# A change to a kernel

A Trainium2 kernel in raw Bass. Each change is traced through the code before it is run; then its result is given, and at the end why.

## The inputs

From the reference program:

~~~python
D_MODEL = 1024
BATCH = 1
SEQ = 512
DEPTH = 2
GRID_W = 64
CTX_LEN = 256
N_MIXERS = 4
HEAD_DIM = 64
ROPE_THETA = 10000.0
Q_BLOCK = 128
NORM_EPS = 1e-6
NEG_INF = -1e30
DA_HEADS = D_MODEL // (2 * HEAD_DIM)
DA_V_DIM = 2 * HEAD_DIM
SWA_HEADS = D_MODEL // HEAD_DIM
SWA_KV_HEADS = 4
SWA_WINDOW = 128
GA_HEADS = D_MODEL // HEAD_DIM
GA_KV_HEADS = 4
NA_HEADS = D_MODEL // HEAD_DIM
NA_ROWS = 8
NA_COLS = 16
N_GROUPS = 4
EXPERTS_PER_GROUP = 8
N_EXPERTS = N_GROUPS * EXPERTS_PER_GROUP
TOP_K = 2
D_EXPERT = D_MODEL // 2
MOE_BLOCK = 128
DEPTH_2 = 1
N_MIX_HEADS = D_MODEL // HEAD_DIM
HEADS_PER_MIXER = N_MIX_HEADS // 4
GROUP_WIDTH = HEADS_PER_MIXER * HEAD_DIM
MOBA_BLOCK = 256
MOBA_TOPK = 3
MLA_Q_RANK = D_MODEL // 4
MLA_KV_RANK = D_MODEL // 8
MLA_NOPE = HEAD_DIM
MLA_ROPE = HEAD_DIM // 2
MLA_V = HEAD_DIM
DILATED_BRANCHES = ((128, 1), (512, 4), (2048, 16))
SWA_KV_HEADS_2 = 2
SWA_KV_WIDTH = SWA_KV_HEADS_2 * HEAD_DIM
D_FF = 4 * D_MODEL
EPS = 1e-6
NEG = -1e30
def setup_inputs(seed=0):
    out = dict(first_inputs(seed))
    for name, value in second_inputs(seed + 1).items():
        if name != "x":
            out[name + "_2"] = value
    return out
def setup_inputs(seed=0):
    import zlib
    import numpy as np
    out = dict(_drawn_inputs(seed))
    spreads = {}
    factors = {'norm1_g': 5.55,
     'norm2_g': 3.397,
     'a_subln_g': 3.884,
     'b_sink': 8.0,
     'moe_router_g_b': 4.532,
     'moe_router_e_b': 7.262,
     'attn_norm_g_2': 2.968,
     'moba_q_g_2': 8.0,
     'moba_k_g_2': 8.0,
     'mla_qlat_g_2': 8.0,
     'mla_kvlat_g_2': 6.88,
     'mla_q_g_2': 8.0,
     'mla_k_g_2': 8.0,
     'dil_q_g_2': 8.0,
     'dil_k_g_2': 8.0,
     'swa_q_g_2': 8.0,
     'swa_k_g_2': 8.0,
     'group_out_g_2': 3.757,
     'mlp_norm_g_2': 3.669,
     'swa_sinks_2': 64.0}
    for name, (base, spread) in spreads.items():
        noise = np.random.default_rng([zlib.crc32(name.encode()), seed]).standard_normal(out[name].shape)
        drawn = base * np.exp(spread * noise) if base else spread * noise
        out[name] = jnp.asarray(drawn.astype(out[name].dtype))
    for name, factor in factors.items():
        out[name] = (out[name] * factor).astype(out[name].dtype)
    return out
~~~

## The kernel

This version passes the check below. Parts that the changes do not touch are left out, as marked.

~~~python
import math
from contextlib import ExitStack
import numpy as np
import concourse.bass as bass
from concourse import mybir
F32 = mybir.dt.float32
I32 = mybir.dt.int32
ALU = mybir.AluOpType
ACT = mybir.ActivationFunctionType
AX = mybir.AxisListType
P = 128
D = 1024
KD = D // P
SEQ, CTX = 512, 256
TX, TC = SEQ // P, CTX // P
NT = TX + TC
HD = 64
NH = D // HD
HALVES = (slice(0, HD), slice(HD, P))
NCHUNK = 512
# ... lines 21 to 35 left out
    both = np.stack([np.concatenate([cos, cos], -1), np.concatenate([-sin, sin], -1)])
# ... lines 37 to 75 left out
    rows = np.arange(NT * P).reshape(NT, P).T
# ... lines 77 to 110 left out
def rsqrt_mean(v, link, out, std, ss, tmp, scale, std_ready=None, gain=1.0):
# ... lines 112 to 129 left out
    heads, width = src.shape[1], src.shape[2]
    pairs = width // (2 * half)
    link(nc.vector.tensor_tensor(out, src, middle(cos, heads), ALU.mult))
    for side in range(2):
# ... lines 134 to 147 left out
    first = KD * SUMMED_GROUPS[0]
# ... lines 149 to 158 left out
def enter_layer_0(nc, e, h_t, q_t, k_t, v, row, stored, next_loads):
    columns = (4, 0, 1, 2, 3, 5)
    groups, width = MOD_GROUPS, 4 * NCHUNK
# ... lines 162 to 170 left out
    after = [range(due[x - 1] if x else KD, due[x]) for x in range(n_spots)]
# ... lines 172 to 176 left out
    ring, w_ring = 3, 2
    ahead = 4
    stats = [slice(0, 4), slice(4, NT)]
    with Phase(nc, "qkv0") as ph:
# ... lines 181 to 188 left out
        mul = ph.sb("mul", [P, 2, KD])
        eps = ph.sb("eps", [P, 1])
        ss, std, rstd, tmp = (ph.sb(x, [P, NT]) for x in ("ss", "std", "rstd", "tmp"))
        w = ph.sb("w", [P, w_ring, KD, NCHUNK])
        rope = ph.sb("rope", [P, 2, SEQ])
        both = ph.sb("both", [P, halves])
# ... lines 195 to 214 left out
        def block_of(i, side, half):
            if i < pairs:
                t, _, one, two = heads_of_pair(i)
                return t[:, (one, two)[side], half * halves:(half + 1) * halves]
            n0 = NCHUNK + 2 * P * side
            return v[:, i - pairs + blocks * half, n0:n0 + 2 * P]
        def weights_of(i, side, k0):
            if i >= pairs:
                return w[:, 1, k0:k0 + 4, 2 * P * side:2 * P * (side + 1)]
            n0 = (i % 2 + 2 * side) * P
# ... lines 225 to 233 left out
        x_in = [ph.sem(f"x_in{t}") for t in range(NT // 2)]
# ... lines 235 to 242 left out
        def _(sp):
            w_view = e["a_w_qkv"][0].rearrange("(k p) n -> p k n", p=P)
            def load_slice(z):
# ... lines 246 to 255 left out
                if g == 0:
                    u, side = k // 2, k % 2
                    n0 = side * D + u * 2 * P
# ... lines 259 to 261 left out
                n0 = g % 3 * width
                sp.dma_start(mod_w[:, mod_slot(z), :], src[:, k, n0:n0 + width]).then_inc(
                    mod_in[mod_slot(z)], 16)
            def load_bias(g):
                if g >= 2:
                    sp.wait_ge(s["rows_done"], g - 1)
                for j in range(4):
                    n0 = g % 3 * width + j * NCHUNK
# ... lines 270 to 290 left out
            def store_rows(g):
                sp.wait_ge(s["rows_done"], g + 1)
                of = 1 if g in SUMMED_GROUPS else 2
                for j in range(4):
                    n0 = g * width + j * NCHUNK
# ... lines 296 to 343 left out
        def _(pe):
# ... lines 345 to 460 left out
            def product(i, x):
                a, b = PRODUCTS[x]
                columns = weights_of(i, a // 2, 4 * (a % 2)) if a < 4 else weight_sum(i, a - 4)
# ... lines 464 to 520 left out
        def _(dve):
# ... lines 522 to 565 left out
                v_.tensor_scalar(x_hat[:, t % 2, :], e["res"][:, t, :], rstd[:, t:t + 1], None,
                                 ALU.mult).then_inc(s["hat_done"], 1)
            def inverse_roots(part):
                cols = stats[part]
# ... lines 570 to 656 left out
            def rotate(i):
                t, _, one, two = heads_of_pair(i)
# ... lines 659 to 695 left out
        def _(act):
# ... lines 697 to 705 left out
            def root(part):
                cols = stats[part]
# ... lines 708 to 774 left out
        ss, root, part = (ph.sb(x, [P, 8]) for x in ("ss", "root", "part"))
# ... lines 776 to 987 left out
def window_attention(nc, e, q_t, k_t, v, o_t, sinks, masks, tables_in, p, next_loads):
# ... lines 989 to 1007 left out
    first = [0]
    for parts in batches:
        first.append(first[-1] + len(parts))
    with Phase(nc, "swa") as ph:
# ... lines 1012 to 1016 left out
        sq, n_g, add = (ph.sb(x, [P, D]) for x in ("sq", "n_g", "add"))
# ... lines 1018 to 1110 left out
        def _(dve):
# ... lines 1112 to 1142 left out
            def add_products(i, c):
# ... lines 1144 to 1149 left out
                cols = slice(c * NCHUNK, (c + 1) * NCHUNK)
                dst = e["res"][:, TC + i, cols]
                v_.tensor_tensor(p["part"], acc[:], p["gate"][:, cols], ALU.mult).then_inc(s["taken"], 1)
                dve.wait_ge(s["taken"], j + 1)
                v_.tensor_tensor(dst, dst, p["part"], ALU.add).then_inc(s["added"], 1)
# ... lines 1155 to 1165 left out
            link(v_.scalar_tensor_tensor(p["mul"][:], p["mul"][:], 1.0, n_g[:], ALU.add, ALU.mult))
# ... lines 1167 to 1218 left out
def finish_out_1(nc, e, o_t, q_t, k_t, logits, ring, p):
    last = TX - 1
    with Phase(nc, "out1") as ph:
        n_rstd, n_tmp = ph.sb("n_rstd", [P, TX]), ph.sb("n_tmp", [P, TX])
# ... lines 1223 to 1282 left out
        def _(dve):
# ... lines 1284 to 1292 left out
            def add_products(c):
                cols = slice(c * NCHUNK, (c + 1) * NCHUNK)
                dst = e["res"][:, TC + last, cols]
                dve.wait_ge(s["mm_done"], c + 1)
                link(v.tensor_tensor(p["part"], acc[c][:], p["gate"][:, cols], ALU.mult))
                v.tensor_tensor(dst, dst, p["part"], ALU.add).then_inc(s["added"], 1)
# ... lines 1299 to 1302 left out
            some, one = slice(0, last), slice(last, TX)
# ... lines 1304 to 1319 left out
        def _(act):
# ... lines 1321 to 1327 left out
            def square(c):
                cols = slice(c * NCHUNK, (c + 1) * NCHUNK)
# ... lines 1330 to 1344 left out
def load_out_weights(sp, w_dram, w, loaded, first=0):
    view = w_dram.rearrange("(k p) n -> p k n", p=P)
    for c in range(2):
        for half in range(2):
# ... lines 1349 to 1353 left out
def project_out(nc, e, name, o, tiles, heads, gain, gain_scale, w_dram, gate, norm_gain, shift_scale,
# ... lines 1355 to 1357 left out
    with Phase(nc, name) as ph:
# ... lines 1359 to 1367 left out
        first = 1 if ready else 0
        place = ready["order"] if quarter else range(nt)
        o_t = None if gain is None else ph.sb("o_t", [P, 2, KD, P])
        gates = ph.sb("gates", [P, len(vecs), D]) if vecs else None
# ... lines 1372 to 1375 left out
        ss, std, rstd, tmp = (ph.sb(x, [P, nt, hh]) for x in ("ss", "std", "rstd", "tmp"))
        n_ss, n_std, n_rstd, n_tmp = (ph.sb(x, [P, nt]) for x in ("n_ss", "n_std", "n_rstd", "n_tmp"))
        part = ph.sb("part", [P, NCHUNK])
        n_g = ph.sb("n_g", [P, D])
        mul, add = (ph.sb(x, [P, len(vecs), D]) if vecs else None for x in ("mul", "add"))
# ... lines 1381 to 1398 left out
        side = lambda t: 0 if t >= TC else 1
# ... lines 1400 to 1446 left out
        def _(act):
# ... lines 1448 to 1465 left out
            def copy_o(i):
                for half in range(2):
# ... lines 1468 to 1470 left out
                    nc.scalar.copy(o_t[:, i % 2, 4 * half:4 * half + 4, :],
                                   tp[half][:]).then_inc(s["tp_read"], 1)
            def copy_h(i):
                for half in range(2):
# ... lines 1475 to 1481 left out
                    nc.scalar.copy(dst, n_tp[half][:]).then_inc(s["n_tp_read"], 1)
            def square_and_root(i):
                act.wait_ge(s["added"], 2 * i + 2)
                nc.scalar.activation(n_sq[:], e["res"][:, tiles[i], :], ACT.Square,
                                     accum_out=n_ss[:, i:i + 1]).then_inc(s["n_sq_done"], 1)
# ... lines 1487 to 1508 left out
        def _(dve):
# ... lines 1510 to 1535 left out
            def add_products(i):
                for c in range(2):
# ... lines 1538 to 1540 left out
                    cols = slice(c * NCHUNK, (c + 1) * NCHUNK)
                    dst = e["res"][:, tiles[i], cols]
# ... lines 1543 to 1550 left out
            def normalise_tile(i):
                t = tiles[i]
                dve.wait_ge(s["n_sq_done"], i + 1)
                one = slice(i, i + 1)
# ... lines 1555 to 1561 left out
                if not vecs:
                    v.scalar_tensor_tensor(out, e["res"][:, t, :], n_rstd[:, one], n_g[:], ALU.mult,
                                           ALU.mult).then_inc(s["h_done"], 1)
# ... lines 1565 to 1571 left out
                v.tensor_tensor(out, out, add_by_k[side(t)], ALU.add).then_inc(s["h_done"], 1)
# ... lines 1573 to 1594 left out
        def _(pe):
            def turn_o(i):
                pe.wait_ge(s["o_done"], i + 1)
                for half in range(2):
                    if i >= 1:
                        pe.wait_ge(s["tp_read"], 2 * i - 1 + half)
# ... lines 1601 to 1605 left out
            def products(i, c):
                if gain is not None:
                    pe.wait_ge(s["tp_read"], 2 * i + 2)
# ... lines 1609 to 1619 left out
            def turn_h(i):
                pe.wait_ge(s["h_done"], i + 1)
                for half in range(2):
                    if i >= 1:
                        pe.wait_ge(s["n_tp_read"], 2 * i - 1 + half)
# ... lines 1625 to 1629 left out
            def route_tile(i):
# ... lines 1631 to 1634 left out
                pe.wait_ge(s["n_tp_read"], 2 * i + 2)
# ... lines 1636 to 1661 left out
def route(nc, e, layer, tiles, logits, r, ring):
    nt = len(tiles)
    with Phase(nc, f"route{layer}") as ph:
        before, lanes, rowid, half, rev = (e[x] for x in ("before", "lanes", "rowid", "half", "rev"))
# ... lines 1666 to 1668 left out
        both = ph.sb("both", [P, nt + 1, NE])
# ... lines 1670 to 1675 left out
        spare = ph.ps("spare", [P, P])
# ... lines 1677 to 1755 left out
RING = 3
ROOT_GUESS = float(0x5f3759df)
def weight_ring(nc, layer, early_down):
    sems = lambda name: [nc.alloc_semaphore(f"moe{layer}_{name}{b}") for b in range(RING)]
    one = lambda name: nc.alloc_semaphore(f"moe{layer}_{name}")
# ... lines 1761 to 1767 stand in the diff
        nc.sbuf_tensor(f"moe{ring['layer']}_{name}{b}", shape, F32, side="right"))
def add_first_slot(nc, ring):
    for name in ("wg", "wu", "wd"):
# ... lines 1771 to 1775 left out
def add_last_results(nc, ring):
    for name, shape, dt in (("y", [P, NCHUNK], F32), ("hit", [P, P], F32), ("share", [P, 1], F32),
                            ("y_idx", [P, 1], I32)):
        ring[name] = ring["second"].enter_context(
            nc.sbuf_tensor(f"moe{ring['layer']}_last_{name}", shape, dt, side="right"))
def add_other_slots(nc, ring):
# ... lines 1782 to 1786 left out
    ring["xg"] = [ring["scope"].enter_context(
        nc.sbuf_tensor(f"moe{ring['layer']}_xg{b}", [P, D // 2], F32, side="right")) for b in range(2)]
def gather_tokens(nc, e, ring, b, places, last_token):
    token_halves = e["h_dram"].rearrange("r (h d) -> (r h) d", h=2)
    nc.gpsimd.indirect_dma_start(
        ring["xg"][b][:], None, token_halves, bass.IndirectOffsetOnAxis(ap=places, axis=0),
        bounds_check=last_token, oob_is_err=False).then_inc(ring["x_in"][b], 16)
# ... lines 1794 to 1796 left out
def next_chunks(ring, widths):
    parts = [ring["wg"][0], ring["wu"][0], ring["wd"][0], ring["wg"][2], ring["wu"][2]]
    return [flat(part)[:, 0:KD * n].rearrange("p (k n) -> p k n", k=KD)
# ... lines 1800 to 1808 stand in the diff
    rows = e["y_dram"].rearrange("r (h d) -> (r h) d", h=2)
    nc.gpsimd.indirect_dma_start(
        rows, bass.IndirectOffsetOnAxis(ap=ring["y_idx"][:], axis=0), ring["y"][:], None,
        bounds_check=rows.shape[0] - 1, oob_is_err=False).then_inc(ring["last_out"], 16)
def load_expert(sp, e, ring, b, x):
    load_gate(sp, e, ring["layer"], ring, b, x)
    load_up(sp, e, ring["layer"], ring, b, x)
    load_down(sp, e, ring["layer"], ring, b, x)
def load_gate(sp, e, layer, ring, b, x):
    rows = e["moe_w_gate"][layer].rearrange("x (p c k) n -> x p (c k n)", c=2, k=4)
    src = rows[x] if isinstance(x, int) else rows[bass.ds(x, 1)].rearrange("o p n -> (o p) n")
    sp.dma_start(ring["wg"][b][:].rearrange("p c k n -> p (c k n)"), src).then_inc(ring["g_in"][b], 16)
def load_up(sp, e, layer, ring, b, x):
    rows = e["moe_w_up"][layer].rearrange("x (p c k) n -> x p (c k n)", c=2, k=4)
    src = rows[x] if isinstance(x, int) else rows[bass.ds(x, 1)].rearrange("o p n -> (o p) n")
    sp.dma_start(ring["wu"][b][:].rearrange("p c k n -> p (c k n)"), src).then_inc(ring["u_in"][b], 16)
def load_down(sp, e, layer, ring, b, x):
# ... lines 1826 to 1831 stand in the diff
    sp.dma_start(next_chunks(ring, widths)[c], part).then_inc(ring["next_in"][c], 16)
def enter_1_loads(e, ring, sp):
    (mul, add), (gates, rest) = ([x[:, i] for i in range(2)] for x in next_vectors(ring))
    sp.dma_start(rest[:, 0, :], bcast_rows(e["norm1_g"][1])).then_inc(ring["vec_in"][0], 16)
    for x in range(2):
        shift, scale = norm_vectors(e, 1, 0)(x)
        sp.dma_start(mul[:, x, :], bcast_rows(scale)).then_inc(ring["vec_in"][x], 16)
# ... lines 1839 to 1843 left out
def while_left(eng, nx, n, one):
# ... lines 1845 to 1848 left out
def experts(nc, e, layer, tiles, r, ring, head, next_loads):
# ... lines 1850 to 1852 left out
    last = NE - 1
    extra_slot, extra_fill = [2, 0], [last // RING + 1, last // RING + 2]
    last_slot, last_fill = last % RING, last // RING + 1
# ... lines 1856 to 1858 left out
    with Phase(nc, f"moe{layer}") as ph:
        wg, wu, wd = ring["wg"], ring["wu"], ring["wd"]
        xg, x_in = ring["xg"], ring["x_in"]
# ... lines 1862 to 1874 left out
        first, more = (ph.sb(x, [P, 2, nt]) for x in ("first", "more"))
# ... lines 1876 to 1886 left out
        down = [ph.ps(f"down{b}", [P, NCHUNK]) for b in range(2)]
        x_slots = h_tp[:, 2:4, 0:nx]
        x_idx_l, xg_l, xg_t_l = ph.sb("x_idx_l", [P, 1], I32), ring["y"], ph.sb("xg_t_l", [P, 4, 2, TB])
# ... lines 1890 to 1900 stand in the diff
        block = ph.block()
# ... lines 1902 to 1907 left out
        def _(sp):
            def refill(done, b, x):
                sp.wait_ge(s["gated"], done)
                load_gate(sp, e, layer, ring, b, x)
# ... lines 1912 to 1918 stand in the diff
            load_down(sp, e, layer, ring, held, held)
# ... lines 1920 to 1927 left out
                    refill(last - 1 + 2 * i2 + b, extra_slot[b], x)
# ... lines 1929 to 1934 stand in the diff
            next_loads(e, ring, sp)
        @block.gpsimd
        def _(pool):
# ... lines 1938 to 1945 left out
            def gather_last():
                nc.gpsimd.tensor_copy(x_idx_l[:], r["index"][:, 0, last:last + 1]).then_inc(
                    s["idx_l_done"], 1)
                pool.wait_ge(s["idx_l_done"], 1)
# ... lines 1950 to 1992 left out
            pool.sem_inc(s["landed"], 1)
            pool.wait_ge(y_out[1], 16 * (NE // 2 - 1 + (n + 1) // 2))
            pool.sem_inc(s["landed"], 1)
            pool.wait_ge(x_in[0], 16 * (NE // 2 + 1 + (n + 1) // 2))
            pool.wait_ge(x_in[1], 16 * (NE // 2 + (n + 1) // 2))
            pool.wait_ge(x_in_l, 16)
            pool.sem_inc(s["landed"], 1)
        @block.tensor
        def _(pe):
# ... lines 2002 to 2005 left out
            def turn_last():
# ... lines 2007 to 2010 left out
                tr.then_inc(s["turned_l"], 1)
# ... lines 2012 to 2020 left out
            def collect_extra():
                pe.wait_ge(s["x_tables_done"], 2)
                pe.wait_ge(s["read_h"], 2)
                for j in range(2 * nt):
                    a, i = j // nt, j % nt
                    for side in range(2):
                        mm = nc.tensor.matmul(x_slots[HALVES[side]], lane[:, a, i, :],
# ... lines 2028 to 2030 left out
            def one_block(i, b, turn, spare, z, fill, collected=True, turned_last=True):
                pe.wait_ge(ring["g_in"][z], 16 * fill)
                pe.wait_ge(s["read_x"], i + 1)
                if spare:
                    pe.wait_ge(s["hid_done"], i - 1)
                expand(gate, wg[z], b, s["gated"], xg_t[b])
                pe.wait_ge(ring["u_in"][z], 16 * fill)
                expand(up, wu[z], b, s["upped"], xg_t[b])
                pe.wait_ge(x_in[1 - b], 16 * (turn + 1 + b))
                if turned_last:
# ... lines 2041 to 2047 stand in the diff
                for k in range(2):
                    tr = nc.tensor.transpose(h_tp[:, k, :], hid[:, k:HF:2], e["ident"][:])
                tr.then_inc(s["turned_h"], 1)
                pe.wait_ge(ring["d_in"][z], 16 * fill)
# ... lines 2052 to 2059 stand in the diff
                                                  start=(k, h) == (0, 0), stop=(k, h) == (1, 1))
                mm.then_inc(s["downed"], 1)
            busy_array(nc, e, down[1], 16)
            pe.wait_ge(x_in[0], 16)
# ... lines 2064 to 2080 left out
            pe.wait_ge(s["read_l"], 1)
            pe.wait_ge(s["hid_done"], i)
            pe.wait_ge(ring["g_in"][last_slot], 16 * last_fill)
# ... lines 2084 to 2093 stand in the diff
                act.wait_ge(s["turned_x"], i + 1)
                nc.scalar.copy(xg_t[b][:].rearrange("p k c n -> p k (c n)"), x_tp[:]).then_inc(
                    s["read_x"], 1)
            def one_block(i, b, spare, more=True):
                act.wait_ge(s["gated"], i + 1)
                if spare:
# ... lines 2100 to 2108 left out
            for i in range(last):
                one_block(i, i % 2, i >= 1)
                if i == 2:
                    act.wait_ge(s["turned_l"], 1)
                    nc.scalar.copy(xg_t_l[:].rearrange("p k c n -> p k (c n)"), x_tp[:]).then_inc(
                        s["read_l"], 1)
# ... lines 2115 to 2117 left out
                for j in range(2):
                    one_block(last + 2 * i2 + j, (last + j) % 2, True)
            while_left(act, nx, n, two_extra)
            i = last + (n + 1) // 2 * 2
            one_block(i, last % 2, True, False)
            act.wait_ge(s["downed"], i + 1)
            nc.scalar.copy(ring["y"][:], down[last % 2][:]).then_inc(s["y_l_done"], 1)
            nc.scalar.activation(root_table[:], e["half"], ACT.Sqrt)
        @block.vector
        def _(dve):
            v = nc.vector
            link = Chain(dve, s["x_step"])
            def token_weights():
                group, one = chosen[:, 0], chosen[:, 1]
                link(v.tensor_reduce(group, r["tg"][:], AX.X, ALU.add))
                link(v.reciprocal(group, group))
                link(v.tensor_scalar(one, r["gap"][:], 1.0, None, ALU.add))
                link(v.reciprocal(one, one))
                link(v.tensor_tensor(r["weight"][:, 0, 0:nt], one, group, ALU.mult))
# ... lines 2137 to 2145 left out
                link(v.tensor_tensor(ring["share"][:], own[:, 0], own[:, 1], ALU.add))
            def last_hits():
                link(v.tensor_copy(token[:, 0:1], r["index"][:, 0, last:last + 1]))
                link(v.tensor_tensor(token[:, 0:1], token[:, 0:1], e["half"][:], ALU.subtract))
                link(v.tensor_scalar(token[:, 0:1], token[:, 0:1], BIG, 0.5, ALU.add, ALU.mult))
                link(v.tensor_scalar(token[:, 0:1], token[:, 0:1], float(-head * P), None, ALU.add))
                v.tensor_scalar(ring["hit"][:], iota, token[:, 0:1], None, ALU.is_equal).then_inc(
# ... lines 2153 to 2208 left out
            def one_block(i, b, spare):
# ... lines 2210 to 2220 left out
                dve.wait_ge(s["downed"], i + 1)
                if spare:
                    dve.wait_ge(s["y_free"], i - 1)
                nc.vector.tensor_copy(y[b][:], down[b][:]).then_inc(s["y_done"], 1)
# ... lines 2225 to 2244 left out
            link(v.reciprocal(sig[:], sig[:]))
            link(v.tensor_tensor(sig[:], sig[:], gate[b][:, 0:HF], ALU.mult))
# ... lines 2247 to 2265 stand in the diff
    return lambda v: (mod_part(e, layer, part)(v), mod_part(e, layer, part + 1)(v))
def routing_tables(nc, stack, scope, layer, nt):
# ... lines 2268 to 2275 left out
def layer_0(nc, e, stack):
# ... lines 2277 to 2281 left out
    with sb("a_buffer", [P, NT * D], F32) as buffer:
        h_t = buffer[:].rearrange("p (k n) -> p k n", k=KD)
        o = buffer[:].rearrange("p (t d) -> p t d", t=NT)
        with sb("a_q", [P, 8, NT * P], F32) as q_t, sb("a_k", [P, 8, NT * P], F32) as k_t, \
# ... lines 2286 to 2289 left out
            def lam_load(sp):
                sp.dma_start(lam_v[:].rearrange("p a d -> p (a d)"),
                             e["a_lam"][0].rearrange("a d -> (a d)").partition_broadcast(P)).then_inc(
# ... lines 2293 to 2314 left out
def enter_layer_1(nc, e, r, ring, h_t, q_t, k_t, v_t, next_loads):
    tiles = [*range(TC, NT), *range(TC)]
    items = [(i, c) for i, t in enumerate(tiles) for c in ([0, 1, 2] if t >= TC else [2])]
    first = [next(j for j, it in enumerate(items) if it[0] == i) for i in range(NT)] + [len(items)]
    side = lambda t: 0 if t >= TC else 1
    with Phase(nc, "qkv1") as ph:
        w = next_chunks(ring, [NCHUNK] * 3)
        (mul, add), (gates, rest) = ([x[:, i] for i in range(2)] for x in next_vectors(ring))
# ... lines 2323 to 2326 left out
        ys = ph.sb("ys", [P, 2, D])
        h, sq = (ph.sb(x, [P, D]) for x in ("h", "sq"))
        eps = ph.sb("eps", [P, 1])
        ss, std, rstd, tmp = (ph.sb(x, [P, NT]) for x in ("ss", "std", "rstd", "tmp"))
# ... lines 2331 to 2341 left out
        def _(sp):
# ... lines 2343 to 2346 left out
            sp.wait_ge(ring["last_out"], 16)
            sp.dma_start(ys[:], src[tiles[1]]).then_inc(s["y_in"], 16)
            sp.dma_start(gates[:, 0, :], bcast_rows(mod_part(e, 0, 5)(0))).then_inc(s["gates_in"], 16)
            load_chunk(sp, ring, e["b_w_qkv"][0], [NCHUNK] * 3, 2)
            sp.dma_start(gates[:, 1, :], bcast_rows(mod_part(e, 0, 5)(1))).then_inc(s["gates_c_in"], 16)
            for i in range(2, NT):
                sp.wait_ge(s["combined"], i - 1)
                sp.dma_start(ys[:], src[tiles[i]]).then_inc(s["y_in"], 16)
            next_loads(sp)
        @block.scalar
        def _(act):
# ... lines 2358 to 2360 left out
                nc.scalar.activation(sq[:], e["res"][:, tiles[i], :], ACT.Square,
                                     accum_out=ss[:, i:i + 1]).then_inc(s["sq_done"], 1)
# ... lines 2363 to 2365 left out
            def copy_h(i):
                t = tiles[i]
                for half in range(2):
                    act.wait_ge(s["n_tp_done"], 2 * i + half + 1)
                    nc.scalar.copy(h_t[:, 4 * half:4 * half + 4, t * P:(t + 1) * P],
                                   n_tp[half][:]).then_inc(s["n_tp_read"], 1)
            def copy_heads(j):
# ... lines 2373 to 2378 left out
                else:
                    cols = slice((t - TC) * P, (t - TC + 1) * P)
                    nc.scalar.activation(q_t[:, 4 * c:4 * c + 4, cols], tp[j % 2][:], ACT.Copy,
                                         scale=-0.125).then_inc(s["tp_read"], 1)
# ... lines 2383 to 2395 left out
        def _(dve):
# ... lines 2397 to 2399 left out
            def combine(i):
# ... lines 2401 to 2405 left out
                link(v.tensor_tensor(a, a, gates[:, side(t), :], ALU.mult))
                v.tensor_tensor(res, res, a, ALU.add).then_inc(s["combined"], 1)
            def norm(i):
                t, one = tiles[i], slice(i, i + 1)
                x = side(t)
                if i in (0, TX):
                    dve.wait_ge(ring["vec_in"][x], 16 * (3 - x))
                    link(v.scalar_tensor_tensor(mul[:, x, :], mul[:, x, :], 1.0, g, ALU.add, ALU.mult))
                dve.wait_ge(s["sq_done"], i + 1)
                rsqrt_mean(v, link, rstd[:, one], std[:, one], ss[:, one], tmp[:, one], 1.0 / D,
# ... lines 2416 to 2424 stand in the diff
                dve.wait_ge(s["mm_done"], j + 1)
# ... lines 2426 to 2428 left out
                src = acc[j % 3][:].rearrange("p (h d) -> p h d", d=HD)
# ... lines 2430 to 2436 left out
                one, keys = twice[:, :, 0, :], src[:, 0:4, :]
# ... lines 2438 to 2442 left out
                v.tensor_copy(v_t[:, t, :], acc[j % 3][:, 4 * HD:8 * HD]).then_inc(s["acc_read"], 1)
            norm(0)
            for i in range(NT):
                mine = list(range(first[i], first[i + 1]))
                if i == 0:
                    dve.wait_ge(s["gates_in"], 16)
# ... lines 2449 to 2459 left out
                    rotate(j)
# ... lines 2461 to 2468 stand in the diff
                        k = 4 * half + q
# ... lines 2470 to 2472 left out
            def turn_heads_of(j):
                pe.wait_ge(s["acc_read"], j + 1)
                if j >= 2:
                    pe.wait_ge(s["tp_read"], j - 1)
# ... lines 2477 to 2484 left out
            for j, (i, c) in enumerate(items):
# ... lines 2486 to 2496 stand in the diff
                if j == first[i + 1] - 1 and i + 1 < NT:
# ... lines 2498 to 2555 left out
def enter_block_2(nc, e, r, ring, buffer, hh, mq, mk, mv, m_gains, m_line):
    chunks = [(n0, min(NCHUNK, QKV2 - n0)) for n0 in range(0, QKV2, NCHUNK)]
    n_chunks = len(chunks)
    ys = buffer[:, 0:2 * D].rearrange("p (a d) -> p a d", a=2)
    h, gates = buffer[:, 2 * D:3 * D], buffer[:, 3 * D:4 * D]
    with Phase(nc, "in2") as ph:
# ... lines 2562 to 2566 left out
        n_ss, n_std, n_rstd, n_tmp = (ph.sb(x, [P, 2, TX]) for x in ("n_ss", "n_std", "n_rstd", "n_tmp"))
        ss, std, rstd, tmp = (ph.sb(x, [P, TX, 24]) for x in ("ss", "std", "rstd", "tmp"))
# ... lines 2569 to 2602 left out
        def _(sp):
# ... lines 2604 to 2606 left out
            sp.wait_ge(ring["last_out"], 16)
            sp.dma_start(ys, src[TC + 1]).then_inc(s["y_in"], 16)
            sp.dma_start(gates, bcast_rows(mod_part(e, 1, 5)(0))).then_inc(s["gates_in"], 16)
# ... lines 2610 to 2623 left out
            for i in range(2, TX):
                sp.wait_ge(s["combined"], i - 1)
                sp.dma_start(ys, src[TC + i]).then_inc(s["y_in"], 16)
        @block.scalar
        def _(act):
# ... lines 2629 to 2670 left out
            def copy_hh(i, c):
                n0, width = chunks[c]
                j = i * n_chunks + c
                act.wait_ge(s["mm_done"], j + 1)
                nc.scalar.copy(hh[:, i, n0:n0 + width], acc[j % 3][:, 0:width]).then_inc(s["hh_read"], 1)
# ... lines 2676 to 2715 left out
        def _(dve):
# ... lines 2717 to 2727 left out
            def inverse_root(kind, i):
                z, one = (0 if kind == "final" else 1), slice(i, i + 1)
                dve.wait_ge(s["n_sq_done"], n_place[kind, i] + 1)
                rsqrt_mean(v, link, n_rstd[:, z, one], n_std[:, z, one], n_ss[:, z, one],
                           n_tmp[:, z, one], 1.0 / D,
                           lambda: dve.wait_ge(s["std_done"], roots[kind, i]))
            def first_norms():
                res, first, second = e["res"][:, TC, :], n_rstd[:, 0, 0:1], n_ss[:, 1, 0:1]
                v.tensor_tensor(h, res, gf, ALU.mult).then_inc(s["gained"], 1)
                inverse_root("final", 0)
                dve.wait_ge(s["n_sq_done"], n_place["norm", 0] + 1)
                link(v.tensor_scalar(second, second, first, first, ALU.mult, ALU.mult))
# ... lines 2740 to 2746 stand in the diff
                inverse_root("final", i)
                v.scalar_tensor_tensor(res, res, n_rstd[:, 0, one], gf, ALU.mult,
# ... lines 2749 to 2752 left out
                v.scalar_tensor_tensor(h, res, n_rstd[:, 1, one], g, ALU.mult,
                                       ALU.mult).then_inc(s["h_done"], 1)
# ... lines 2755 to 2791 left out
            def keys_and_values(i):
# ... lines 2793 to 2797 left out
                v.tensor_copy(mv[:, i, :, :], both[:, :, HD:P]).then_inc(s["kv_read"], 1)
# ... lines 2799 to 2813 left out
            dve.wait_ge(s["gates_in"], 16)
# ... lines 2815 to 2828 left out
                if 2 <= i < TX:
                    mla_scaled(i - 2)
# ... lines 2831 to 2838 stand in the diff
                        k = 4 * half + q
                        tr = nc.tensor.transpose(tp[half][:, q, :], h[:, k * P:(k + 1) * P],
                                                 e["ident"][:])
                    tr.then_inc(s["tp_done"], 1)
            def products(i, c):
                n0, width = chunks[c]
# ... lines 2845 to 2855 stand in the diff
                mm.then_inc(s["mm_done"], 1)
            def turn_latents(i):
# ... lines 2858 to 2907 left out
def turn_heads(nc, e, hh, mq, mk, q_t, k_t, gains, line, next_loads):
    with Phase(nc, "turn2") as ph:
        left = slice(2, TX)
        sq = ph.sb("sq", [P, 2, TX - 2, 4, QK])
        ss, std, rstd, tms = (ph.sb(x, [P, 2, TX - 2, 4]) for x in ("ss", "std", "rstd", "tms"))
# ... lines 2913 to 2956 left out
        def _(dve):
# ... lines 2958 to 2960 left out
            for c in range(2):
                v.tensor_copy(dk[:, :, c:4:2, :], heads_of(hh[:, :, 2208:2336], HD)).then_inc(
# ... lines 2963 to 2995 left out
def causal_attention(nc, e, q_t, k_t, hh, mv, o, sinks, masks, sinks_in, masks_in, gain, next_loads):
# ... lines 2997 to 3014 left out
    first = [0]
    for parts in batches:
        first.append(first[-1] + len(parts))
    with Phase(nc, "att2") as ph:
# ... lines 3019 to 3024 left out
        ss, root, part = (ph.sb(x, [P, 4]) for x in ("ss", "root", "part"))
# ... lines 3026 to 3082 left out
        def _(dve):
# ... lines 3084 to 3104 left out
            def finish(x):
# ... lines 3106 to 3111 left out
                v.tensor_tensor(dst, out[x % 2][:], inner(tot, HD), ALU.mult).then_inc(
# ... lines 3113 to 3182 left out
MLP_GROUPS = 8
SIDE = FF // 2
# ... lines 3185 to 3191 left out
def load_step(sp, e, w, loaded, n):
    part = w[mlp_slot(n)]
    for side in range(2):
        if n < UP_STEPS:
            n0 = side * SIDE + n * 2 * P
# ... lines 3197 to 3211 left out
def mlp(nc, e, h, w, buffer, loaded):
    pairs = 2 * UP_STEPS
    last = MLP_GROUPS - 1
    half = SEQ // 2
    with Phase(nc, "mlp") as ph:
# ... lines 3217 to 3227 left out
        down = lambda d: (d // MLP_GROUPS, d % MLP_GROUPS)
        bank = lambda q, x: acc[(x + 7 * q) % 8]
# ... lines 3230 to 3238 left out
        def _(sp):
# ... lines 3240 to 3243 left out
            for q in range(2):
                for x, (t, c) in enumerate([(q, 0), (q + 2, 1), (q, 1), (q + 2, 0)]):
                    cols = slice(c * NCHUNK, (c + 1) * NCHUNK)
# ... lines 3247 to 3531 left out
    e["res"] = nc.alloc_sbuf_tensor("res", [P, NT, D], F32).ap()
# ... lines 3533 to 3571 left out
~~~

## The check

Each version is built for the chip and then run in the instruction-level simulator with its race detector on. The run must end, and the outputs must be finite and agree with the reference within bounds. A version can fail by a data race, a semaphore race, a deadlock, NaN or inf, wrong values, a read of memory that it has not written, or a refusal by the build. The simulator fills memory that was never written with NaN and refuses most reads of bytes that still belong to an earlier tile.

## Change 1, to the kernel above

~~~diff
--- before.py
+++ after.py
@@ -1761,7 +1761,8 @@
     return dict(first=ExitStack(), second=ExitStack(), scope=ExitStack(), layer=layer, early_down=early_down, wg={}, wu={},
                 wd={}, g_in=sems("g_in"), u_in=sems("u_in"), d_in=sems("d_in"),
                 next_in=[one(f"next_in{c}") for c in range(5)], vec_in=[one(f"vec_in{x}") for x in range(2)],
-                x_in=[one(f"x_in{b}") for b in range(2)], last_out=one("last_out"))
+                x_in=[one(f"x_in{b}") for b in range(2)], last_out=one("last_out"),
+                tail_in=one("tail_in"))
 def add_part(nc, ring, scope, name, b):
     shape = [P, FE // P, D] if name == "wd" else [P, 2, 4, FE]
     ring[name][b] = ring[scope].enter_context(
@@ -1800,9 +1801,9 @@
             for part, n in zip(parts, widths)]
 def next_vectors(ring):
     return [flat(ring[name][2]).rearrange("p (v x d) -> p v x d", v=2, x=2) for name in ("wg", "wu")]
-def last_part(nc, ring, out):
+def last_part(nc, ring, y, out):
     for half in range(2):
-        mm = nc.tensor.matmul(out[half], ring["hit"][HALVES[half], :], ring["y"][HALVES[half], :],
+        mm = nc.tensor.matmul(out[half], ring["hit"][HALVES[half], :], y[HALVES[half], :],
                               start=True, stop=True)
     return mm
 def scatter_last(nc, e, ring):
@@ -1826,6 +1827,11 @@
     rows = e["moe_w_down"][layer].rearrange("x (p h k) n -> x p (h k n)", h=2, k=2)
     src = rows[x] if isinstance(x, int) else rows[bass.ds(x, 1)].rearrange("o p n -> (o p) n")
     sp.dma_start(ring["wd"][b][:].rearrange("p a n -> p (a n)"), src).then_inc(ring["d_in"][b], 16)
+def load_down_in_halves(sp, e, layer, ring, b, x):
+    rows = e["moe_w_down"][layer].rearrange("x (p h k) n -> x p h (k n)", h=2, k=2)
+    for half, landed in enumerate((ring["d_in"][b], ring["tail_in"])):
+        part = ring["wd"][b][:, 2 * half:2 * half + 2, :]
+        sp.dma_start(part.rearrange("p a n -> p (a n)"), rows[x][:, half]).then_inc(landed, 16)
 def load_chunk(sp, ring, w, widths, c):
     n0 = sum(widths[:c])
     part = w.rearrange("(k p) n -> p k n", p=P)[:, :, n0:n0 + widths[c]]
@@ -1890,11 +1896,12 @@
         root_table = ph.sb("root_table", [P, 1])
         hits, token = ph.sb("hits", [P, 2, nt]), ph.sb("token", [P, 1])
         tail = flat(ring["wd"][2]).rearrange("p (v d) -> p v d", v=4)
-        ys, gates, gated_share = tail[:, 0:2, :], tail[:, 2, :], tail[:, 3, :]
+        ys, gates = tail[:, 0:2, :], tail[:, 2, :]
+        gates_by_half, gated_y = tail[:, 3, 0:NCHUNK], tail[:, 3, NCHUNK:]
         part = [gate[0][:], up[0][:]]
         names = ("y_free idx_done turned_x read_x gated upped expd hid_done indexed landed "
                  "turned_h read_h downed y_done step x_step x_tables_done x_slots_done x_read x_ready "
-                 "idx_l_done turned_l read_l hits_done y_l_done part_done gates_in ys_in")
+                 "idx_l_done turned_l read_l hits_done y_l_done gated_done part_done gates_in ys_in")
         s = {x: ph.sem(x) for x in names.split()}
         x_in_l = nc.alloc_semaphore(f"moe{layer}_x_in_l")
         y_out = [nc.alloc_semaphore(f"moe{layer}_y_out{b}") for b in range(2)]
@@ -1912,7 +1919,10 @@
                 sp.wait_ge(s["upped"], done)
                 load_up(sp, e, layer, ring, b, x)
                 sp.wait_ge(s["downed"], done)
-                load_down(sp, e, layer, ring, b, x)
+                if isinstance(x, int) and x == last:
+                    load_down_in_halves(sp, e, layer, ring, b, x)
+                else:
+                    load_down(sp, e, layer, ring, b, x)
             for b in range(2):
                 sp.wait_ge(x_in[b], 16)
             held = 1 if ring["early_down"] else 2
@@ -1929,6 +1939,10 @@
             while_left(sp, nx, n, two_extra)
             sp.wait_ge(s["downed"], last + (n + 1) // 2 * 2)
             sp.dma_start(gates, bcast_rows(mod_part(e, layer, 5)(0))).then_inc(s["gates_in"], 16)
+            for half in range(2):
+                columns = mod_part(e, layer, 5)(0)[half * NCHUNK:(half + 1) * NCHUNK]
+                sp.dma_start(gates_by_half[HALVES[half], :], columns.partition_broadcast(HD)).then_inc(
+                    s["gates_in"], 16)
             sp.wait_ge(s["landed"], 2)
             rows = e["y_dram"].rearrange("(a t p) d -> t p a d", a=2, p=P)
             sp.dma_start(ys, rows[head]).then_inc(s["ys_in"], 16)
@@ -2041,7 +2055,7 @@
                     pe.wait_ge(s["read_l"], 1)
                 turn_x(1 - b)
                 contract(i, b, spare, z, fill, collected)
-            def contract(i, b, spare, z, fill, collected):
+            def contract(i, b, spare, z, fill, collected, by_halves=False):
                 pe.wait_ge(s["hid_done"], i + 1)
                 if collected:
                     pe.wait_ge(s["x_read"], 1)
@@ -2052,8 +2066,10 @@
                 pe.wait_ge(s["read_h"], i + 1)
                 if spare:
                     pe.wait_ge(s["y_done"], i - 1)
-                for k in range(2):
-                    for h in range(2):
+                for h in range(2):
+                    if h and by_halves:
+                        pe.wait_ge(ring["tail_in"], 16)
+                    for k in range(2):
                         for c in range(2):
                             mm = nc.tensor.matmul(down[b][halves[c], :], hid_t[:, k, h, :],
                                                   wd[z][:, 2 * h + k, c * NCHUNK:(c + 1) * NCHUNK],
@@ -2084,10 +2100,10 @@
             expand(gate, wg[last_slot], b, s["gated"], xg_t_l)
             pe.wait_ge(ring["u_in"][last_slot], 16 * last_fill)
             expand(up, wu[last_slot], b, s["upped"], xg_t_l)
-            contract(i, b, True, last_slot, last_fill, True)
+            contract(i, b, True, last_slot, last_fill, True, True)
             pe.wait_ge(s["hits_done"], 1)
-            pe.wait_ge(s["y_l_done"], 1)
-            last_part(nc, ring, part).then_inc(s["part_done"], 1)
+            pe.wait_ge(s["gated_done"], 1)
+            last_part(nc, ring, gated_y, part).then_inc(s["part_done"], 1)
         @block.scalar
         def _(act):
             def read_x(i, b):
@@ -2247,19 +2263,20 @@
             dve.wait_ge(s["upped"], i + 1)
             v.tensor_tensor(hid[:], sig[:], up[b][:, 0:HF], ALU.mult).then_inc(s["hid_done"], 1)
             res, one = e["res"][:, head, :], slice(head_tile, head_tile + 1)
-            dve.wait_ge(s["gates_in"], 16)
-            link(v.tensor_scalar(gated_share, gates, ring["share"][:], None, ALU.mult))
+            dve.wait_ge(s["gates_in"], 48)
             dve.wait_ge(s["ys_in"], 16)
             link(v.tensor_scalar(ys[:, 0, :], ys[:, 0, :], r["weight"][:, 0, one], None, ALU.mult))
             link(v.scalar_tensor_tensor(ys[:, 0, :], ys[:, 1, :], r["weight"][:, 1, one], ys[:, 0, :],
                                         ALU.mult, ALU.add))
             link(v.tensor_tensor(ys[:, 0, :], ys[:, 0, :], gates, ALU.mult))
             link(v.tensor_tensor(res, res, ys[:, 0, :], ALU.add))
+            dve.wait_ge(s["downed"], i + 1)
+            v.tensor_tensor(gated_y, down[b][:], gates_by_half, ALU.mult).then_inc(s["gated_done"], 1)
             dve.wait_ge(s["part_done"], 1)
             for half in range(2):
                 cols = slice(half * NCHUNK, (half + 1) * NCHUNK)
-                link(v.tensor_tensor(ys[:, 0, cols], part[half], gated_share[:, cols], ALU.mult))
-                link(v.tensor_tensor(res[:, cols], res[:, cols], ys[:, 0, cols], ALU.add))
+                link(v.scalar_tensor_tensor(res[:, cols], part[half], ring["share"][:], res[:, cols], ALU.mult,
+                                            ALU.add))
 def mod_part(e, layer, part):
     return lambda v: e["mod_dram"][v, (layer * 6 + part) * D:(layer * 6 + part + 1) * D]
 def norm_vectors(e, layer, part):
@@ -2416,9 +2433,12 @@
                            lambda: dve.wait_ge(s["std_done"], i + 1))
                 if i:
                     dve.wait_ge(s["n_tp_done"], 2 * i)
-                link(v.scalar_tensor_tensor(h[:], e["res"][:, t, :], rstd[:, one],
-                                            mul[:, side(t), :], ALU.mult, ALU.mult))
-                v.tensor_tensor(h[:], h[:], add[:, side(t), :], ALU.add).then_inc(s["h_done"], 1)
+                width = D if i else NCHUNK
+                for n0 in range(0, D, width):
+                    cols = slice(n0, n0 + width)
+                    link(v.scalar_tensor_tensor(h[:, cols], e["res"][:, t, cols], rstd[:, one],
+                                                mul[:, x, cols], ALU.mult, ALU.mult))
+                    v.tensor_tensor(h[:, cols], h[:, cols], add[:, x, cols], ALU.add).then_inc(s["h_done"], 1)
             def rotate(j):
                 i, c = items[j]
                 t = tiles[i]
@@ -2461,8 +2481,8 @@
         @block.tensor
         def _(pe):
             def turn_h(i):
-                pe.wait_ge(s["h_done"], i + 1)
                 for half in range(2):
+                    pe.wait_ge(s["h_done"], i + 2 if i else 1 + half)
                     if i >= 1:
                         pe.wait_ge(s["n_tp_read"], 2 * i - 1 + half)
                     for q in range(4):
@@ -2486,11 +2506,13 @@
                 t = tiles[i]
                 if i == 0:
                     pe.wait_ge(ring["next_in"][c], 16)
-                if j == first[i]:
+                if j == first[i] and i:
                     pe.wait_ge(s["n_tp_read"], 2 * i + 2)
                 if j >= 3:
                     pe.wait_ge(s["acc_read"], j - 2)
                 for k in range(KD):
+                    if j == 0 and k % 4 == 0:
+                        pe.wait_ge(s["n_tp_read"], 1 + k // 4)
                     mm = nc.tensor.matmul(acc[j % 3][:], h_t[:, k, t * P:(t + 1) * P], w[c][:, k, :],
                                           start=(k == 0), stop=(k == KD - 1))
                 mm.then_inc(s["mm_done"], 1)
@@ -2740,7 +2762,10 @@
                 dve.sem_inc(s["second_ready"], 1)
                 inverse_root("norm", 0)
                 link(v.tensor_tensor(n_rstd[:, 1, 0:1], n_rstd[:, 1, 0:1], first, ALU.mult))
-                v.scalar_tensor_tensor(h, h, n_rstd[:, 1, 0:1], g, ALU.mult, ALU.mult).then_inc(s["h_done"], 1)
+                for half in range(2):
+                    cols = slice(half * NCHUNK, (half + 1) * NCHUNK)
+                    v.scalar_tensor_tensor(h[:, cols], h[:, cols], n_rstd[:, 1, 0:1], g[:, cols], ALU.mult,
+                                           ALU.mult).then_inc(s["h_done"], 1)
                 v.scalar_tensor_tensor(res, res, first, gf, ALU.mult, ALU.mult).then_inc(s["finaled"], 1)
             def norms(i):
                 res, one = e["res"][:, TC + i, :], slice(i, i + 1)
@@ -2831,8 +2856,8 @@
         @block.tensor
         def _(pe):
             def turn_h(i):
-                pe.wait_ge(s["h_done"], i + 1)
                 for half in range(2):
+                    pe.wait_ge(s["h_done"], i + 2 if i else 1 + half)
                     if i >= 1:
                         pe.wait_ge(s["tp_read"], 2 * i - 1 + half)
                     for q in range(4):
@@ -2845,11 +2870,13 @@
                 j = i * n_chunks + c
                 if i == 0:
                     pe.wait_ge(loaded[c], 16)
-                if c == 0:
+                if c == 0 and i:
                     pe.wait_ge(s["tp_read"], 2 * i + 2)
                 if j >= 3:
                     pe.wait_ge(s["hh_read"], j - 2)
                 for k in range(KD):
+                    if j == 0 and k % 4 == 0:
+                        pe.wait_ge(s["tp_read"], 1 + k // 4)
                     mm = nc.tensor.matmul(acc[j % 3][:, 0:width], h_tile[:, k, :],
                                           w[c][:, k, :], start=(k == 0),
                                           stop=(k == KD - 1))
~~~

### Trace

1. The diff, in order.
 - `weight_ring` gains semaphore `tail_in`.
 - `last_part` takes `y` as an argument.
 - `load_down_in_halves` splits one `wd` load over `d_in[b]` and `tail_in`; `refill` uses it for `x == last`.
 - `tail[:, 3]` is split into `gates_by_half` (columns 0:512) and `gated_y` (512:1024); semaphore `gated_done` is new.
 - SP issues two more gate DMAs on `gates_in`.
 - `contract` makes `h` the outer loop and can wait on `tail_in`.
 - PE waits `gated_done` instead of `y_l_done` before `last_part`.
 - VectorE multiplies `down[b]` by the gates and finishes with `scalar_tensor_tensor`.
 - `qkv1` and `in2`: tile 0's `h` is signalled by halves, and PE waits by halves.

2. Split load. `last` = 31, `last_slot` = 31 % 3 = 1, `last_fill` = 11. Slot 1 holds experts 1, 4, ..., 31, which is 11 fills, so the first half brings `d_in[1]` to 176 = 16 * 11. The old row order was `(p h k)` with `h` and `k` flattened. `rows[x][:, half]` is `[128, 2048]` and lands in `wd[:, 2*half:2*half+2, :]`, the same bytes. `extra_slot` is [2, 0], so slot 1 is not refilled after that. Could `d_in` reach 176 from the wrong half? The second half increments only `tail_in`, so no.

3. `contract`. The order is now (h,k) = (0,0), (0,1), (1,0), (1,1). `start=(k, h) == (0, 0)` marks the first trip and `stop` the last. The weights read at h = 0 are `wd[:, 0:2]`, covered by `d_in`; at h = 1 they are `wd[:, 2:4]`, covered by `tail_in` >= 16 when `by_halves`. For other blocks, one DMA fills all of `wd`. Each `c` goes to its own partition half, so one group's start does not clear the other's bits. This closes.

4. New users of `wd[2]`. SP waits `s["downed"], last + (n + 1) // 2 * 2`, so every block before the last has finished with slot 2. The three gate DMAs give 48, and VectorE waits for 48, the whole total, so no partial count can pass it. The destinations are disjoint from `ys` and from `gated_y`. `gated_y` is first written by VectorE after that wait, hence after PE's old reads. `gates_by_half` gets columns 0:512 on partitions 0-63 and 512:1024 on 64-127, matching `down` split by `halves[c]`. The next chunks use `wd[0]`, `wg[0]`, `wu[0]`, `wg[2]`, `wu[2]`, not `wd[2]`.

5. Arithmetic at the end. Previously: (hit^T y) * gates * share. Now: hit^T (y * gates) * share. `hit` selects tokens, the gate depends on the column and the share on the output partition, so the two agree. `scalar_tensor_tensor` has one PSUM tensor, `part[half]`, one SBUF tensor, `res`, and a [P,1] scalar. The first product has one PSUM input and one SBUF input. Both are legal. PE reads `gated_y` after `gated_done`; the preceding `res` additions are linked.

6. The removed `y_l_done` wait. `last_part` no longer reads `ring["y"]`, and it writes `gate[0]` and `up[0]`, neither of which the ACT copy reads. PE's earlier `hid_done` wait covers the previous reader of those banks. Nothing is lost on PE's side.

7. Readers of `down[b]` in the last block. ScalarE has `act.wait_ge(s["downed"], i + 1)` and then `nc.scalar.copy(ring["y"][:], down[last % 2][:]).then_inc(s["y_l_done"], 1)`. VectorE now has `dve.wait_ge(s["downed"], i + 1)` and then `v.tensor_tensor(gated_y, down[b][:], gates_by_half, ALU.mult)`. Here `last % 2` = 1, and the last block's `b` is the same buffer: one 2 KiB bank, all four quadrants.
 Does anything order these two reads? ScalarE's copy signals only `y_l_done`, and VectorE's printed lines wait on `gates_in`, `ys_in` and `downed`, never on `y_l_done`. In the other direction, ScalarE waits on no `gated_done`. Both are released by the same increment of `downed`; if VectorE has finished its `ys` work by then, they start together. If `ys` is late, they may miss each other, but only by timing.
 The Trainium skill's PSUM page says that ScalarE and VectorE accessing one bank and quadrant at once raises `PSUM_COLLISION`, reads against reads included, and that colliding reads mostly return wrong data. Before the change only ScalarE read this bank in the last block. VectorE's `tensor_copy` of `down[b]` in `one_block` reads earlier contents, and PE's `y_done` wait orders it. So the suspicion does not close: this is an unordered pair on one bank.

8. `qkv1` halves. `norm(0)` adds two to `h_done` and each later tile adds one, so after `norm(i)` the count is i + 2. `turn_h(0)` waits 1 then 2; `turn_h(1)` waits 3; `turn_h(5)` waits 7. Half 0 turns k = 0..3, columns 0:512, which are exactly the columns signalled first. VectorE's second-half writes touch other bytes. For j = 0, PE waits `n_tp_read` 1 before k = 0 and 2 before k = 4; `copy_h` writes `h_t[:, 4*half:...]` in that order. For i >= 1 the wait `2 * i + 2` stays. Closed.

9. `in2` halves. `first_norms` now adds two to `h_done`, and `norms(i)` adds one, so the same values hold: 1, 2, then 3 for i = 1 and 5 for i = 3. The `tp_read` waits 1 and 2 at j = 0 match the existing pattern `2 * i - 1 + half`. The lines that copy `tp` into `h_tile` are left out. In-place writes of `h` by column halves do not overlap what PE reads after the first signal.

10. Weighing. The split load, the counts 48 and 176, the halves and the algebra hold. What remains is step 7: ScalarE and VectorE read `down[1]` after the same `downed` value with no edge between them. It is possible on some schedules, not certain on all, and whether the check flags two reads is the open point. No other fault competes with it. The forecast is a PSUM bank conflict, with real weight left on a pass.

Verdict before the run: it fails with a data race (chance of passing: 47 in 100).

### Result

The version failed with a data race.

~~~text
PsumBankConflict: PSUM bank conflict (core 0): DVE READ(moe0_down1) and the earlier Activation READ(moe0_down1) both use PSUM bank 7, partitions 0-31, and nothing orders them: the earlier instruction is Activation instruction #455 and engine DVE is only synchronized with Activation instructions through #454.
Prior Instruction I-8523 : ACT TensorCopy wait:S[moe0_downed]>=R[Activation_tmp_8513] out=[dt.float32@moe0_last_y_set:[[512, 128], [1, 512]]] in=[dt.float32@moe0_down1_set:[[512, 128], [1, 512]]]  update:S[moe0_y_l_done]++1
Current Instruction I-9109 : DVE TensorTensor wait:S[moe0_downed]>=R[DVE_tmp_9087] out=[dt.float32@moe0_wd2_set+3584:[[4096, 128], [1, 512]]] in=[dt.float32@moe0_down1_set:[[512, 128], [1, 512]], dt.float32@moe0_wd2_set+3072:[[4096, 128], [1, 512]]] op=AluOpType.mult  update:S[moe0_gated_done]++1
~~~

## Why change 1 failed

Another version passed the same check. Against the failing version:

~~~diff
--- before.py
+++ after.py
@@ -2136,7 +2136,7 @@
             while_left(act, nx, n, two_extra)
             i = last + (n + 1) // 2 * 2
             one_block(i, last % 2, True, False)
-            act.wait_ge(s["downed"], i + 1)
+            act.wait_ge(s["gated_done"], 1)
             nc.scalar.copy(ring["y"][:], down[last % 2][:]).then_inc(s["y_l_done"], 1)
             nc.scalar.activation(root_table[:], e["half"], ACT.Sqrt)
         @block.vector
~~~

The change adds a second reader of the last block's result in PSUM tensor `moe0_down1`. After the last block ScalarE runs `nc.scalar.copy(ring["y"][:], down[last % 2][:])`, released by `act.wait_ge(s["downed"], i + 1)`. The new VectorE line `v.tensor_tensor(gated_y, down[b][:], gates_by_half, ALU.mult)` is released by the same count, `dve.wait_ge(s["downed"], i + 1)`. The copy signals only `y_l_done`, and no printed VectorE line waits on that. The message says this: DVE is synchronized with Activation only through #454, and the copy is #455. Both use bank 7; it names partitions 0-31.

In the kernel before the change, PE waited on `y_l_done` before `last_part`, and VectorE's final steps waited on `part_done`; VectorE did not read the bank at that point.

The repair makes ScalarE wait on `gated_done`, which the VectorE multiply increments on completion. The copy then starts after the VectorE read has ended, so the pair is truly ordered, not hidden.

The deciding rule comes from the message: two engines' accesses to one PSUM bank and quadrant that nothing orders are a conflict, reads against reads included; the Trainium skill's PSUM page says that such accesses collide when they are made at once. By that page a chip is harmed whenever the two overlap: error 1004 and mostly wrong data. How often they overlap there: not run.

The trace in hindsight. The forecast was right. Step 7 decided it: it found the pair, the shared `downed` count and the missing edge in both directions. Step 10 left open "whether the check flags two reads"; the result settles that it does.

Step 6 is true only for PE: its "Nothing is lost on PE's side" holds, but the dropped `y_l_done` wait had also carried ScalarE's copy to VectorE through `part_done`.

Step 9 rested on left-out lines for the copy into `h_tile`. The passing version keeps the split loads and the half-tile signals, so the simulator accepts those.

To carry over. When a change gives a second engine a read of a PSUM tensor that another engine already reads, look for a wait between the two readers: being released by the same producer's semaphore orders neither against the other.
